# A change to a kernel

A Trainium2 kernel in raw Bass. Each change is traced through the code before it is run; then its result is given, and at the end why.

## The inputs

From the reference program:

~~~python
D_MODEL = 1024
BATCH = 1
SEQ = 256
DEPTH = 1
N_MIXERS = 4
HEAD_DIM = 64
N_Q_HEADS = D_MODEL // HEAD_DIM
N_KV_HEADS = 4
GQA_GROUP = N_Q_HEADS // N_KV_HEADS
ATTN_Q_DIM = N_Q_HEADS * HEAD_DIM
ATTN_KV_DIM = N_KV_HEADS * HEAD_DIM
ATTN_IN_DIM = ATTN_Q_DIM + 2 * ATTN_KV_DIM
SWA_WINDOW = 128
SWA_BLOCK = 128
MOBA_BLOCK = 256
MOBA_TOP_K = 3
MOBA_Q_CHUNK = 64
GLA_HEADS = 4
GLA_KEY_DIM = D_MODEL // (2 * GLA_HEADS)
GLA_VAL_DIM = D_MODEL // GLA_HEADS
GLA_GATE_RANK = 16
GLA_GATE_TEMP = 16.0
GLA_IN_DIM = 2 * GLA_HEADS * GLA_KEY_DIM + 2 * GLA_HEADS * GLA_VAL_DIM + GLA_GATE_RANK
HGRN_EXPAND = 128
HGRN_HEADS = D_MODEL // HGRN_EXPAND
HGRN_KEY_DIM = HGRN_EXPAND
HGRN_VAL_DIM = D_MODEL // HGRN_HEADS
HGRN_IN_DIM = 4 * D_MODEL
LIN_CHUNK = 64
D_FF = ((8 * D_MODEL + 3 * 256 - 1) // (3 * 256)) * 256
RMS_EPS = 1e-6
DEPTH_2 = 2
N_EVEN = (DEPTH_2 + 1) // 2
N_ODD = DEPTH_2 // 2
A_WIDTH = D_MODEL // 2
A_HEADS = 4
A_HEAD_DIM = A_WIDTH // A_HEADS
C_NOPE = 64
def setup_inputs(seed=0):
    out = dict(first_inputs(seed))
    for name, value in second_inputs(seed + 1).items():
        if name != "x":
            out[name + "_2"] = value
    return out
def setup_inputs(seed=0):
    import zlib
    import numpy as np
    out = dict(_drawn_inputs(seed))
    spreads = {}
    factors = {'norm_mix': 3.932,
     'norm_ffn': 3.049,
     'ab_norm_2': 3.131,
     'ab_head_g_2': 8.0,
     'ab_v_g_2': 6.694,
     'ab_bs_2': 6.406,
     'c_norm_2': 8.0,
     'c_q_g_2': 8.0,
     'c_kv_g_2': 8.0,
     'ffn_norm_2': 2.67,
     'final_norm_2': 2.84}
    for name, (base, spread) in spreads.items():
        noise = np.random.default_rng([zlib.crc32(name.encode()), seed]).standard_normal(out[name].shape)
        drawn = base * np.exp(spread * noise) if base else spread * noise
        out[name] = __import__('jax').numpy.asarray(drawn.astype(out[name].dtype))
    for name, factor in factors.items():
        out[name] = (out[name] * factor).astype(out[name].dtype)
    return out
~~~

## The kernel

This version passes the check below. Parts that the changes do not touch are left out, as marked.

~~~python
import math
from contextlib import ExitStack
import concourse.bass as bass
from concourse import mybir
F32 = mybir.dt.float32
F32R = mybir.dt.float32r
I32 = mybir.dt.int32
ALU = mybir.AluOpType
ACT = mybir.ActivationFunctionType
AX = mybir.AxisListType.X
P = 128
SEQ = 256
NT = SEQ // P
DM = 1024
# ... lines 15 to 28 left out
CH, CN, CR, CV = 16, 64, 32, 64
CD = CN + CR
QL, KVL = 384, 256
CIN = QL + KVL + CR
QUADS = CH // 4
PAIRS = CH // 2
SCALE = CD ** -0.5
HALF = CR // 2
# ... lines 37 to 42 left out
def weight_schedule():
# ... lines 44 to 46 left out
    at = [0]
    sched = {}
# ... lines 49 to 73 left out
    at[0] = 0
# ... lines 75 to 89 left out
    for n in (KVL + CR, KVL + CR, QL, QL):
# ... lines 91 to 93 left out
    for _ in range(QUADS):
        add("c_uq", (QL // P, 4 * CD))
# ... lines 96 to 99 left out
def build(nc, t_in, out):
    sched, n_chunks, plain_slot = weight_schedule()
    order = [c for phase in sched.values() for c in phase]
    ctx = ExitStack()
    with ctx:
# ... lines 105 to 113 left out
        x_norm = sb("x_norm", [P, NT, DM])
# ... lines 115 to 120 left out
        swap = sb("swap", [P, P])
# ... lines 122 to 147 left out
        used = [0]
        def take(parts, *shape):
            n = math.prod(shape)
            a = arena[0:parts, used[0]:used[0] + n]
            used[0] += n
            assert used[0] <= ARENA, used[0]
            if len(shape) == 1:
                return a
            names = "abcd"[:len(shape)]
            return a.rearrange(f"p ({' '.join(names)}) -> p {' '.join(names)}",
                               **{names[i]: shape[i] for i in range(len(shape))})
# ... lines 159 to 161 left out
        used[0] = 0
# ... lines 163 to 178 left out
        assert used[0] <= ARENA - P
        used[0] = 0
# ... lines 181 to 188 left out
        num_at = used[0]
# ... lines 190 to 210 left out
        used[0] = 5168
        both_gains = take(P, DM)
        used[0] = num_at
        ab_junk = take(P, NT, DM)
        used[0] = num_at
# ... lines 216 to 219 left out
        g4 = x_norm[0:AH, 0, :].rearrange("p (k t) -> p k t", k=4)
        g_am = x_norm[0:AH, 1, :].rearrange("p (k t) -> p k t", k=4)
        g_nM = x_norm[0:AH, 0, 0:2 * SEQ].rearrange("p (d t) -> p d t", d=2)
        used[0] = 0
        c_qn = take(P, CH // 2, SEQ)
        c_kn = take(P, CH // 2, SEQ)
        c_v = take(P, NT, CH * CV)
        c_qr = take(P, QUADS, SEQ)
        c_kr = take(P, SEQ)
        c_cs = take(P, 2, SEQ)
        c_p = take(P, 2, 2, NT * SEQ)
        pT_at = used[0]
        c_pT = take(P, 2, 2, 2, SEQ)
        c_gain = take(P, QL + KVL)
        c_krt = take(P, 4, NT, HALF)
        c_kr4 = take(P, NT, 4, CR)
        c_ss = take(P, NT, 2)
        c_ms = take(P, NT, 2)
        c_rs = take(P, NT, 2)
        c_var = take(P, NT)
        c_ev = take(P, NT)
        c_r = take(P, NT)
        c_nm = take(P, PAIRS, 2, NT)
# ... lines 243 to 249 stand in the diff
        c_of = x_norm[:, 0, 512:1024]
        c_rdx = x_norm[:, 1, 0:512].rearrange("p (t h e) -> p t h e", t=NT, h=4)
        psum = ctx.enter_context(nc.psum_tensor("bank", [P, 8, 512], F32))
        bank = [psum[:, i] for i in range(8)]
        S = {n: ctx.enter_context(nc.semaphore(n)) for n in (
            "hi_done lo_done mm_done acc_done head_loaded head_hi head_lo x0_loaded x1_loaded sinks_loaded small_loaded ws_loaded pos_loaded "
            "gain_loaded cgain_loaded consts_ready dist_step "
            "resid_ready ssq_ready rstd_ready xn_ready t_psum xTh_ready xTl_ready "
            "params_psum params_ready wsT_psum wsT_ready rope_angle rope_ready "
            "act_chain dve_chain pool_chain ab_uh ab_ul ab_r2_ready ab_rc_ready ab_diag_ready ab_R_psum ab_scaled "
            "warm_ready gain_rows_loaded gain_cols_psum gain_cols_ready "
            "head1_loaded head2_loaded head_t head_xh head_xl swa_rb_ready swa_R_psum swap_ready "
            "ff1_sg ff1_h ff1_t ff1_hi ff1_lo ff2_t ff2_relu ff2_h ff2_hi ff2_lo "
            "swa_q_ready swa_k_ready swa_v_ready swa_scores swa_biased swa_nmax swa_probs swa_pt_psum "
            "swa_pt_ready swa_sinks_ready swa_normed swa_o_psum swa_oh_ready swa_ol_ready "
            "g_raw_ready g4_loaded g_abs_ready g_ln_ready g_rows_ready g_cols_psum g_cols_ready g_em_ready "
            "qk_padded conv_begun conv_ready qk_ready v1_ready u_ready vb_ready sig_ready "
# ... lines 267 to 269 left out
            "c_vh c_vl c_v_psum c_v_ready c_k_psum c_k_ready c_qn_psum c_qn_ready c_raw_ready c_swap_psum c_rope_ready "
            "c_krT_psum c_krT_ready c_scores c_nmax c_probs c_pt_psum c_pt_ready c_rden_ready c_rdx_ready c_R_psum c_R_ready "
            "c_o_psum c_of_ready c_oh c_ol "
            "out_stored"
        ).split()}
        loaded = [ctx.enter_context(nc.semaphore(f"slot{s}_loaded")) for s in range(SLOTS)]
        block = ctx.enter_context(nc.Block())
        ffn_phases = ("ffn2a", "ffn2b")
        AB_OUT_ORDER = (2, 3, 0, 1)
        ab_slot = (4, 5, 6, 7, 0, 1, 2, 3)
        AB_BANK = (4, 5, 6, 7, 0, 1, 2, 3, 4, 6, 7, 6, 7)
        phase_of_norm = {1: "swa_out", 2: "ffn1", 4: "ab_out", 5: "ffn2a", 6: "c_out", 7: "ffn2b"}
        additions = {n: i for i, n in enumerate(phase_of_norm)}
        LATENTS = ((0, 1), (0, 0), (1, 1), (1, 0))
        LAT_COLS = (slice(0, QL), slice(QL, QL + KVL))
        LAT_TILES = (slice(0, 3), slice(3, 5))
        LAT_BANK = (1, 0, 3, 2)
        V_BANK = ((4, 6), (5, 4))
# ... lines 288 to 294 stand in the diff
        DEFERRED = (4, 6)
        UNSCALED = (2, 3, 4, 5, 6)
        rstd_turn = {nt: i + 1 for i, nt in enumerate(nt for nt in norm_order if nt[0] not in UNSCALED)}
        SWA_PT_BANK = ((2, 3, 2), (2, 3, 2), (2, 3, 2), (2, 0, 1))
        HALF_D = (slice(0, DM // 2), slice(DM // 2, DM))
        def half_turn(n, t, j):
            return 2 * turn[n, t] - 1 + j
        def xn_turn(n, t, j):
            return 2 * xn_order.index((n, t)) + 1 + j - 2 * NT
        def quarter(first, second, t, q):
            i = 4 * t + q
            return S[(first, second)[i % 2]], i // 2 + 1
        def quarter_bank(q):
            return bank[q][:, 0:2 * P]
        def latent_psum(i):
            t, j = LATENTS[i]
            k = LAT_TILES[j]
# ... lines 312 to 321 left out
        def raw_values(ch):
            return mixed(ch, CN + CV, slice(CN, CN + CV))
        def raw_nope(ch):
            return mixed(ch, CN + CV if ch.shape[0] == 2 else CD, slice(0, CN))
        def raw_rope(ch):
            return mixed(ch, CD, slice(CN, CD))
# ... lines 328 to 331 left out
        def rope_part(ring, ch):
            return grouped(ring, ch, CN, CR)
        def score_bank(p, e):
            return 4 + 2 * (p % 2) + e
# ... lines 336 to 338 left out
        def _(sp):
# ... lines 340 to 363 left out
            for i, ch in zip((5, 4, 0, 1, 2, 3), sched["swa_in"]):
                if ch.index == 0:
                    for q, done in enumerate((S["head_loaded"], S["head1_loaded"], S["head2_loaded"], loaded[ch.slot])):
                        k = slice(2 * q, 2 * q + 2)
# ... lines 368 to 415 left out
            for i, ch in enumerate(sched["c_in"]):
                at, half = ((QL, KVL + CR), (0, QL))[i // 2], slice(4 * (i % 2), 4 * (i % 2) + 4)
# ... lines 418 to 420 left out
            for i, ch in enumerate(sched["c_uq"]):
# ... lines 422 to 427 left out
            for t in range(NT):
                for j in range(2):
                    sp.wait_ge(S["xn_ready"], xn_turn(7, t, j))
                    sp.dma_start(o[:, t, HALF_D[j]], x_norm[:, t, HALF_D[j]]).then_inc(S["out_stored"], 16)
# ... lines 432 to 435 left out
        def _(pool):
# ... lines 437 to 516 left out
            def group_rstd(sumsq, ready, count=1, at=slice(0, 8)):
# ... lines 518 to 526 left out
            for p in range(2):
                group_rstd("h_sumsq", "h_rstd", p + 1, slice(4 * p, 4 * p + 4))
# ... lines 529 to 541 left out
            for n in range(QUADS):
# ... lines 543 to 548 left out
        def _(act):
# ... lines 550 to 556 left out
            def high(ch, it=0, stride=0):
# ... lines 558 to 560 left out
                act.activation(view(w_hi, ch), view(w_raw, ch), ACT.Copy).then_inc(S["hi_done"], 1)
            def high_half(ch, half):
                if half == 0:
                    act.wait_ge(loaded[ch.slot], 16 * (ch.use + 1))
                    act.wait_ge(S["mm_done"], ch.prev + 1)
                ins = act.activation(view(w_hi, ch)[:, half], view(w_raw, ch)[:, half], ACT.Copy)
                if half:
                    ins.then_inc(S["hi_done"], 1)
# ... lines 569 to 572 left out
            def sum_squares(n, t, js=(0, 1)):
                for j in js:
                    if n == 0:
                        act.wait_ge(S[("x0_loaded", "x1_loaded")[t]], 16)
                    elif n == 3:
# ... lines 578 to 585 left out
                    aside = (ab_junk if n == 2 else squares if n in UNSCALED else x_norm)[:, t, HALF_D[j]]
                    act.activation(aside, x_res[:, t, HALF_D[j]], ACT.Square, scale=DM ** -0.5,
                                   accum_out=ssq[:, t, j:j + 1]).then_inc(S["ssq_ready"], 1)
            def transposed_high(n, t, halves=(0, 1)):
                for half in halves:
                    act.wait_ge(S["t_psum"], 4 * n + 2 * t + half + 1)
                    act.activation(xT_hi[:, t, 4 * half:4 * half + 4, :].rearrange("p k c -> p (k c)"),
                                   bank[2 * t + half][:], ACT.Copy).then_inc(S["xTh_ready"], 1)
# ... lines 594 to 604 left out
            def scaled_high(t, q):
                act.wait_ge(*quarter("head_t", "t_psum", t, q))
                for i in range(2):
                    k = 2 * q + i
                    last = act.activation(xT_hi[:, t, k, :], quarter_bank(q)[:, i * P:(i + 1) * P], ACT.Copy,
                                          scale=gain_cols[:, k:k + 1])
                last.then_inc(quarter("head_xh", "xTh_ready", t, q)[0], 1)
            def head_high(ch, at, ready, done):
                act.wait_ge(ready, 16)
                act.activation(view(w_hi, ch)[:, at], view(w_raw, ch)[:, at], ACT.Copy).then_inc(done, 1)
# ... lines 615 to 617 left out
            for q, ready in enumerate((S["head_loaded"], S["head1_loaded"], S["head2_loaded"], loaded[0])):
                scaled_high(0, q)
                head_high(c[0], slice(2 * q, 2 * q + 2), ready, S["hi_done"] if q == 3 else S["head_hi"])
            for q in range(4):
                scaled_high(1, q)
            for half in range(2):
                head_high(c[1], slice(4 * half, 4 * half + 4), loaded[1], S["hi_done"] if half else S["head_hi"])
# ... lines 625 to 631 left out
            for t in range(NT):
                last = act.activation(swa_v[:, t], bank[5][:, t * CW:(t + 1) * CW], ACT.Copy, scale=rstd[:, t:t + 1])
# ... lines 634 to 644 left out
            def swa_transposed(g, u):
# ... lines 646 to 648 left out
                act.activation(swa_pT[:, g % 2, 4 * u:4 * u + 4, :].rearrange("p a b -> p (a b)"),
                               bank[SWA_PT_BANK[g][u]][:], ACT.Copy).then_inc(S["swa_pt_ready"], 1)
            def swa_operand(g):
                act.wait_ge(S["swa_o_psum"], g + 1)
                act.activation(xT_hi[:, :, 2 * g:2 * g + 2, :], bank[3][:].rearrange("p (k t c) -> p t k c", t=NT, k=2),
                               ACT.Copy).then_inc(S["swa_oh_ready"], 1)
# ... lines 655 to 690 left out
            def hidden_high(i, it=0, buf=0):
                act.wait_ge(S["ff1_h"], i + 1 + it)
                act.activation(ff_hi[buf][:], ff_h[:], ACT.Copy).then_inc(S["ff1_hi"], 1)
            def first_hidden_high(transposed, count, ready):
                act.wait_ge(S[transposed], count)
                act.activation(ff_hi[0][:], bank[2][:].rearrange("p (a b) -> p a b", a=2), ACT.Copy).then_inc(S[ready], 1)
# ... lines 697 to 721 left out
            def plain_high(t):
                for half in range(2):
                    act.wait_ge(S["t_psum"], 4 * 2 + 2 * t + half + 1)
                    act.activation(uT_hi[:, t, 4 * half:4 * half + 4, :].rearrange("p k c -> p (k c)"),
                                   bank[2 * t + half][:], ACT.Copy).then_inc(S["ab_uh"], 1)
            def scaled_high(t, half):
                act.wait_ge(S["ab_scaled"], 2 * t + half + 1)
                act.activation(xT_hi[:, t, 4 * half:4 * half + 4, :].rearrange("p k c -> p (k c)"),
                               bank[2 * t + half][:], ACT.Copy).then_inc(S["xTh_ready"], 1)
            def mixing_values():
                act.wait_ge(S["mm_done"], c[1].index + 1)
                for t in range(NT):
                    act.activation(ab_v1[:, t, :, 0:AD], bank[4 + t][:].rearrange("p (a b) -> p a b", a=AH),
                                   ACT.Copy, scale=ab_rc[:, t:t + 1]).then_inc(S["v1_ready"], 1)
# ... lines 736 to 740 left out
            def token_factors():
                act.wait_ge(S["ab_rc_ready"], NT)
                for t in range(NT):
                    last = act.activation(ab_diag[:, t], ident[:], ACT.Copy, scale=ab_rc[:, t:t + 1])
# ... lines 745 to 771 left out
            for i in range(4):
                ch = c[5 + i]
                act.wait_ge(S["mm_done"], ch.index + 1)
                act.activation(ab_pad[:, 2 * i:2 * i + 2, 2:2 + SEQ], pairs(5 + i), ACT.Copy).then_inc(S["qk_padded"], 1)
                for f in range(2):
                    j = 8 * (CONV // 2) + 2 * i + f
                    last = act.activation(ab_cv[:, 2 * i + f], pairs(5 + i)[:, f], ACT.Copy, scale=pcols[:, j:j + 1])
# ... lines 779 to 799 left out
            def numerators(h):
                for d in range(2):
                    act.wait_ge(S["num_psum"], 2 * h + d + 1)
                    act.activation(ab_num[:, d, h], bank[4 + d][:, 0:2 * (AD + 1)].rearrange("p (t v) -> p t v", t=NT),
                                   ACT.Copy).then_inc(S["num_ready"], 1)
            def full_high(j):
                act.wait_ge(S["ab_full"], j + 1)
                k = ab_slot[j]
                act.activation(xT_hi[:, :, k, :], ab_cv[:, j, :].rearrange("p (t c) -> p t c", t=NT),
                               ACT.Copy).then_inc(S["ab_hi"], 1)
# ... lines 810 to 881 left out
            def latent_squares(i):
# ... lines 883 to 890 left out
                act.activation(x_norm[:, t, a], bank[4 + 2 * t + 1 - j][:, 0:a.stop - a.start], ACT.Square,
                               scale=(QL, KVL)[j] ** -0.5, accum_out=c_ss[:, t, j:j + 1]).then_inc(S["c_ssq"], 1)
            def latent_high(i):
                act.wait_ge(S["c_t_psum"], i + 1)
                t, k, src = latent_psum(i)
                act.activation(xT_hi[:, t, k, :], src, ACT.Copy).then_inc(S["c_xh"], 1)
            def high_values(ch):
                act.wait_ge(loaded[ch.slot], 16 * (ch.use + 1))
                act.wait_ge(S["mm_done"], ch.prev + 1)
                act.activation(headed(value_part(w_hi, ch), CV), raw_values(ch), ACT.Copy).then_inc(S["c_vh"], 1)
            def high_keys(ch):
                act.activation(headed(nope_part(w_hi, ch), CN), raw_nope(ch), ACT.Copy).then_inc(S["hi_done"], 1)
                split[0] += 1
            def high_queries(ch):
                act.wait_ge(loaded[ch.slot], 16 * (ch.use + 1))
                act.wait_ge(S["mm_done"], ch.prev + 1)
                act.activation(headed(nope_part(w_hi, ch), CN), raw_nope(ch), ACT.Copy)
                act.activation(headed(rope_part(w_hi, ch), CR), raw_rope(ch), ACT.Copy).then_inc(S["hi_done"], 1)
                split[0] += 1
            def values(count, i, t):
                act.wait_ge(S["c_v_psum"], count)
                act.activation(c_v[:, t, i * 512:(i + 1) * 512], bank[V_BANK[i][t]][:], ACT.Copy).then_inc(S["c_v_ready"], 1)
            def query_tiles(n):
                act.wait_ge(S["c_qn_psum"], n + 1)
                act.activation(c_qn[:, 2 * n:2 * n + 2, :].rearrange("p a b -> p (a b)"), bank[QN_BANK[n]][:],
# ... lines 916 to 922 stand in the diff
            high_values(kv[0])
            latent_high(0)
            latent_high(1)
            high_values(kv[1])
            latent_squares(2)
            high_keys(kv[0])
            latent_squares(3)
            latent_high(2)
            high_keys(kv[1])
            act.wait_ge(S["c_cs_psum"], 1)
            act.activation(c_cs.rearrange("p a b -> p (a b)"), bank[1][:], ACT.Copy, scale=-SCALE).then_inc(S["c_cs_ready"], 1)
            values(1, 0, 0)
            values(2, 1, 0)
            latent_high(3)
            high_queries(q[0])
            values(3, 0, 1)
            high_queries(q[1])
            values(4, 1, 1)
            high_queries(q[2])
            query_tiles(0)
            high_queries(q[3])
            query_tiles(1)
            rope_raw(0)
            act.wait_ge(S["c_krT_psum"], 1)
            act.activation(c_kr, bank[4][:, 0:SEQ], ACT.Copy).then_inc(S["c_krT_ready"], 1)
# ... lines 948 to 954 stand in the diff
                    act.wait_ge(S["c_pt_psum"], p - 1)
                for e in range(2):
                    h = 2 * p + e
                    for t in range(NT):
                        at = slice(t * SEQ, (t + 1) * SEQ)
                        act.activation(c_p[:, p % 2, e, at], bank[score_bank(p, e)][:, at], ACT.Exp, scale=-1.0,
                                       bias=c_nm[:, p, e, t:t + 1], accum_out=c_sum[:, t, h:h + 1]).then_inc(S["c_probs"], 1)
            def denominators(n):
                act.wait_ge(S["c_R_psum"], n + 1)
                if n:
                    act.wait_ge(S["c_of_ready"], n)
                act.activation(c_R, bank[1][:], ACT.Copy).then_inc(S["c_R_ready"], 1)
# ... lines 967 to 980 stand in the diff
            output_high(QUADS - 1)
            high_upto(o[3].index + 1)
            for ch in o[:2]:
                high_upto(ch.index + 1 + SLOTS)
            c = sched["ffn2b"]
            enter_deferred(5, 6, c[2].index + 1)
            squared_relu(1, 0)
            sum_squares(7, 0)
            sum_squares(7, 1)
        @block.vector
        def _(dve):
            chain = [0]
            def step(ins):
                chain[0] += 1
                ins.then_inc(S["dve_chain"], 1)
                dve.wait_ge(S["dve_chain"], chain[0])
            dve.memset(warm, 0.0).then_inc(S["warm_ready"], 1)
# ... lines 998 to 1002 left out
            def low_half(ch, half):
                if half == 0:
                    dve.wait_ge(S["hi_done"], ch.index + 1)
                ins = dve.tensor_tensor(view(w_lo, ch)[:, half], view(w_raw, ch)[:, half],
                                        view(w_hi, ch)[:, half].bitcast(F32), ALU.subtract)
                if half:
                    ins.then_inc(S["lo_done"], 1)
# ... lines 1010 to 1019 left out
            def transposed_low(n, t, halves=(0, 1)):
                for half in halves:
                    dve.wait_ge(S["xTh_ready"], 4 * n + 2 * t + half + 1)
                    k = slice(4 * half, 4 * half + 4)
# ... lines 1024 to 1026 left out
            def add_residual(n, t, js=(0, 1)):
                for j in js:
# ... lines 1029 to 1036 left out
                    elif n - 1 in DEFERRED:
# ... lines 1038 to 1042 left out
            def enter(use, n, second, then):
                def part(half):
                    dve.wait_ge(S["hi_done"], second.index + 1)
                    k = slice(4 * half, 4 * half + 4)
# ... lines 1047 to 1050 left out
                normalise(n, 0, x_norm)
# ... lines 1052 to 1056 left out
                normalise(n, 1, x_norm)
                transposed_low(use, 1)
                low_upto(then)
            def gained(n, t, j):
# ... lines 1061 to 1063 left out
                dve.tensor_tensor(x_norm[:, t, d], x_res[:, t, d], gain[:, n % 2, d], ALU.mult).then_inc(S["xn_ready"], 1)
            def enter_deferred(use, n, then, second=None):
                def part(half):
                    if half == 0:
                        dve.wait_ge(S["hi_done"], second.index + 1)
                    k = slice(4 * half, 4 * half + 4)
# ... lines 1070 to 1126 left out
            for q in range(4):
                scaled_low(0, q)
                if q < 3:
                    head_low(c[0], slice(2 * q, 2 * q + 2), S["head_hi"], q + 1, S["head_lo"])
                else:
                    head_low(c[0], slice(6, 8), S["hi_done"], 1, S["lo_done"])
            for q in range(4):
                scaled_low(1, q)
            head_low(c[1], slice(0, 4), S["head_hi"], 4, S["head_lo"])
            head_low(c[1], slice(4, 8), S["hi_done"], 2, S["lo_done"])
            split[0] = 2
            dve.wait_ge(S["consts_ready"], 1)
            for a in range(2):
                dve.tensor_copy(swap.rearrange("p (j a i) -> p j a i", a=2, i=HALF)[:, :, a],
# ... lines 1141 to 1147 left out
            for half in range(2):
                h = slice(64 * half, 64 * half + 64)
# ... lines 1150 to 1176 left out
            def swa_maxima(g):
                hs = slice(4 * g, 4 * g + 4)
# ... lines 1179 to 1192 left out
            def swa_operand(g):
                dve.wait_ge(S["swa_oh_ready"], g + 1)
                k = slice(2 * g, 2 * g + 2)
# ... lines 1196 to 1269 left out
            def both_gained(t, j):
                d = HALF_D[j]
                dve.wait_ge(S["resid_ready"], 4 * additions[2] + 2 * t + j + 1)
                dve.tensor_tensor(x_norm[:, t, d], x_res[:, t, d], both_gains[:, d], ALU.mult).then_inc(S["xn_ready"], 1)
# ... lines 1274 to 1277 left out
            def plain_low(t, halves=(0, 1)):
                for half in halves:
                    dve.wait_ge(S["ab_uh"], 2 * t + half + 1)
                    k = slice(4 * half, 4 * half + 4)
# ... lines 1282 to 1332 left out
            def gate_rows():
# ... lines 1334 to 1336 left out
                ways = (slice(None), slice(None, None, -1))
# ... lines 1338 to 1394 left out
            def sumsq_of_outputs(p):
                hs = slice(2 * p, 2 * p + 2)
# ... lines 1397 to 1417 left out
            def normalised_outputs(p):
                hs = slice(2 * p, 2 * p + 2)
# ... lines 1420 to 1501 left out
            def latent_norm(i):
# ... lines 1503 to 1505 left out
                dve.scalar_tensor_tensor(out=x_norm[:, t, a], in0=bank[4 + 2 * t + 1 - j][:, 0:a.stop - a.start],
# ... lines 1507 to 1512 left out
            def rope_key(t):
                x1, x2 = bank[4 + 2 * t][:, KVL:KVL + HALF], bank[4 + 2 * t][:, KVL + HALF:KVL + CR]
# ... lines 1515 to 1522 left out
                dve.tensor_tensor(c_kr4[:, t, :, HALF:CR], c_krt[:, 2, t:t + 1].broadcast_to(four),
# ... lines 1524 to 1535 left out
            def low_queries(ch):
# ... lines 1537 to 1539 left out
                dve.tensor_tensor(headed(rope_part(w_lo, ch), CR), raw_rope(ch), headed(rope_part(w_hi, ch), CR).bitcast(F32),
                                  ALU.subtract).then_inc(S["lo_done"], 1)
                split[0] += 1
            def key_tiles(i, m):
# ... lines 1544 to 1548 left out
                dve.tensor_copy(c_kn[:, at:at + 2, :].rearrange("p a b -> p (a b)"),
# ... lines 1550 to 1552 left out
            def rope_cos(j):
                dve.wait_ge(S["c_raw_ready"], j + 1)
                dve.tensor_tensor(c_qr[:, 2 * j:2 * j + 2, :], bank[QR_BANK[j]][:].rearrange("p (a b) -> p a b", a=2),
                                  turned(0), ALU.mult)
            def rope_sin(j):
                dve.wait_ge(S["c_swap_psum"], j + 1)
                tmp = c_tmp.rearrange("p (a b) -> p a b", a=2)
                step(dve.tensor_tensor(tmp, bank[SWAP_BANK[j]][:].rearrange("p (a b) -> p a b", a=2), turned(1), ALU.mult))
                q = c_qr[:, 2 * j:2 * j + 2, :]
                dve.tensor_tensor(q, q, tmp, ALU.add).then_inc(S["c_rope_ready"], 1)
            q, o = sched["c_uq"], sched["c_out"]
# ... lines 1564 to 1568 left out
            latent_low(1)
            low_values(1)
            latent_norm(2)
            rope_key(1)
            low_keys(0)
            latent_low(2)
            latent_norm(3)
            low_keys(1)
            latent_low(3)
            low_queries(q[0])
            key_tiles(0, 0)
            key_tiles(0, 1)
            low_queries(q[1])
            key_tiles(1, 0)
            key_tiles(1, 1)
            low_queries(q[2])
            dve.wait_ge(S["c_cs_ready"], 1)
            low_queries(q[3])
# ... lines 1587 to 1593 stand in the diff
                dve.tensor_reduce(c_nm[:, p].rearrange("p e t -> p (e t)"), psum[:, b:b + 2].rearrange("p b (t k) -> p (b t) k", t=NT),
                                  axis=AX, op=ALU.min).then_inc(S["c_nmax"], 1)
            def reciprocals(n):
                dve.wait_ge(S["c_probs"], 8 * (n + 1))
                hs = slice(4 * n, 4 * n + 4)
# ... lines 1599 to 1604 stand in the diff
            def output(n):
                dve.wait_ge(S["c_o_psum"], 2 * n + 2)
                dve.wait_ge(S["c_R_ready"], n + 1)
                if n:
                    dve.wait_ge(S["c_ol"], n)
                dve.tensor_tensor(c_of, bank[0][:], c_R, ALU.mult).then_inc(S["c_of_ready"], 1)
            def output_low(n):
                dve.wait_ge(S["c_oh"], n + 1)
                k = slice(2 * n, 2 * n + 2)
# ... lines 1614 to 1634 stand in the diff
            c = sched["c_out"]
            low_upto(c[3].index + 1)
            low_upto(c[0].index + 1 + SLOTS)
            low_upto(c[1].index + 1 + SLOTS)
            enter_deferred(5, 6, sched["ffn2b"][2].index + 1)
            squared_relu(1, 0)
            for t in range(NT):
                add_residual(7, t)
                normalise(7, t, x_norm)
        @block.tensor
        def _(pe):
            def product(out, sh, sl, mh, ml, first, last):
                pe.matmul(out, sh, mh, start=first, stop=False)
                pe.matmul(out, sh, ml, start=False, stop=False)
                return pe.matmul(out, sl, mh, start=False, stop=last)
            def arrived(ch, it=0, stride=0):
                pe.wait_ge(S["lo_done"], ch.index + 1 + it * stride)
            def feature_major(ch, dst, between=None):
# ... lines 1653 to 1665 left out
            def token_major(ch, dst, kts=KT, k0=0, ts=(0, 1), tile0=None, low_count=None, at=()):
                hi, lo = view(w_hi, ch), view(w_lo, ch)
                for t in ts:
# ... lines 1669 to 1680 left out
            def accumulate(ch, stat_hi, stat_lo, first=False, end=False, ts=(0, 1), js=(0, 1), phase_end=False, norm=None,
                           done=(1, 1)):
                hi, lo = view(w_hi, ch), view(w_lo, ch)
                for t in ts:
                    for j in js:
                        if norm and (t, j) == ((1, 0) if norm in UNSCALED else (1, 1)):
                            transpose_tile(0, norm)
                        for k in range(2):
                            last = product(bank[4 + 2 * t + j][:], stat_hi(t, k), stat_lo(t, k),
                                           hi[:, k, 512 * j:512 * j + 512], lo[:, k, 512 * j:512 * j + 512],
                                           first and k == 0, end and k == 1)
# ... lines 1692 to 1695 left out
            def operand_out(ch, i, **more):
                arrived(ch)
                accumulate(ch, lambda t, k: xT_hi[:, t, 2 * i + k, :], lambda t, k: xT_lo[:, t, 2 * i + k, :], **more)
            def transpose_tile(t, n=None, halves=(0, 1)):
                for half in halves:
                    if n is not None:
                        pe.wait_ge(S["xn_ready"], xn_turn(n, t, half))
                    for k in range(4):
                        kk = 4 * half + k
                        last = pe.transpose(bank[2 * t + half][:, k * P:(k + 1) * P],
                                            x_norm[:, t, kk * P:(kk + 1) * P], ident[:])
# ... lines 1707 to 1738 left out
            def by_tile(ch, dst, **more):
                def visit(t, low_count=None, at=()):
                    if t == 0:
                        arrived(ch)
                    token_major(ch, dst, ts=(t,), low_count=low_count, at=at, **more)
# ... lines 1744 to 1802 left out
            def swa_scores(g, half):
# ... lines 1804 to 1810 left out
                for qs, ks, cs in ((slice(0, P), slice(0, P), slice(0, P)), (slice(P, SEQ), slice(0, SEQ), slice(P, SWA_COLS))):
                    for e in range(2):
                        at = slice(64 * e, 64 * e + 64)
# ... lines 1814 to 1850 left out
            def out_part(i, t, j, **more):
# ... lines 1852 to 1854 left out
                operand_out(o[i], i, ts=(t,), js=(j,), first=i == 0, end=i == 3, phase_end=i == 3, **more)
# ... lines 1856 to 1907 left out
            first, second = by_tile(c[0], halves(0)), by_tile(c[1], halves(1))
            first(0, low_count=4 + 1)
            second(0, at=((4, lambda: transpose_tile(1, 1, (0,))), (6, lambda: transpose_tile(1, 1, (1,)))))
            first(1, low_count=4 + 3)
            second(1)
            gate(c[2], 1, between=hidden_transposes("ff1_h", 1, "ff1_t"))
            down(c[3], 0, first=True)
# ... lines 1915 to 1925 left out
            down(c[-2], N1 - 2, ts=(0,))
            down(c[-1], N1 - 1, buf=1, ts=(0,), end=True, phase_end=True)
            down(c[-2], N1 - 2, ts=(1,))
            down(c[-1], N1 - 1, buf=1, ts=(1,), end=True, phase_end=True, norm=3)
# ... lines 1930 to 2048 left out
            operand_out(o[0], AB_OUT_ORDER[0], first=True, ts=(1,), done=None)
            pe.wait_ge(S["num_ready"], 8)
            operand_out(o[0], AB_OUT_ORDER[0], first=True, ts=(0,), done=(0, 1))
            pe.wait_ge(S["ab_lo"], 4)
            operand_out(o[1], AB_OUT_ORDER[1], ts=(0,))
            outputs_T(1)
            operand_out(o[1], AB_OUT_ORDER[1], ts=(1,))
            for t in range(NT):
                if t == 0:
                    pe.wait_ge(S["ab_lo"], 6)
                operand_out(o[2], AB_OUT_ORDER[2], ts=(t,))
                if t == 0:
                    pe.wait_ge(S["ab_lo"], 8)
                operand_out(o[3], AB_OUT_ORDER[3], ts=(t,), end=True, phase_end=True, norm=4)
# ... lines 2063 to 2070 left out
            def squared_relu(f, use, n):
# ... lines 2072 to 2074 left out
                down2(f, c[2], 0, 0, first=True)
# ... lines 2076 to 2083 left out
                for t in range(NT):
                    down2(f, c[-2], N2 - 2, 0, ts=(t,))
                    down2(f, c[-1], N2 - 1, 1, ts=(t,), end=True, phase_end=True, norm=(5, None)[f])
# ... lines 2087 to 2109 left out
            def latent_transposes(i):
                pe.wait_ge(S["c_cn_ready"], i + 1)
                t, k, dst = latent_psum(i)
                for kk in range(k.start, k.stop):
                    last = pe.transpose(dst[:, kk - k.start, :], x_norm[:, t, kk * P:(kk + 1) * P], ident[:])
# ... lines 2115 to 2131 left out
            def feature_tile(dst, hi, lo, tiles, j):
                for k in range(tiles.stop - tiles.start):
                    kk = tiles.start + k
                    last = product(dst.rearrange("p (t c) -> p t c", t=NT), hi[:, k, j * P:(j + 1) * P], lo[:, k, j * P:(j + 1) * P],
                                   xT_hi[:, :, kk, :], xT_lo[:, :, kk, :], k == 0, kk == tiles.stop - 1)
                return last
            def keys(i):
                ch = sched["c_ukv"][i]
                arrived(ch)
                hi, lo = nope_part(w_hi, ch), nope_part(w_lo, ch)
                for m in range(2):
                    for j in range(2):
                        last = feature_tile(bank[K_BANK[i][m]][:, j * SEQ:(j + 1) * SEQ], hi, lo, LAT_TILES[1], 2 * m + j)
                    last.then_inc(S["c_k_psum" if m == 0 else "mm_done"], 1)
            def queries(n):
                ch = sched["c_uq"][n]
                arrived(ch)
                hi, lo = nope_part(w_hi, ch), nope_part(w_lo, ch)
# ... lines 2150 to 2161 stand in the diff
            values(1, 0)
            pe.wait_ge(S["c_csT_ready"], 1)
            for w in range(2):
                for t in range(NT):
                    at = (2 * w + t) * P
                    last = pe.transpose(bank[1][:, at:at + P], c_csT[:, w, t].rearrange("p j a i -> p (j a i)"), ident[:])
            last.then_inc(S["c_cs_psum"], 1)
            pe.wait_ge(S["c_xl"], 3)
            values(0, 1)
            latent_transposes(3)
            pe.wait_ge(S["c_cs_ready"], 1)
            keys(0)
            pe.wait_ge(S["c_v_ready"], 1)
            values(1, 1)
            pe.wait_ge(S["c_v_ready"], 2)
            keys(1)
            pe.wait_ge(S["c_xl"], 4)
            pe.wait_ge(S["c_v_ready"], 3)
            queries(0)
            queries(1)
            pe.wait_ge(S["c_v_ready"], 4)
            for t in range(NT):
                last = pe.transpose(bank[4][:, t * P:(t + 1) * P], c_kr4[:, t].rearrange("p j e -> p (j e)"), ident[:])
            last.then_inc(S["c_krT_psum"], 1)
            pe.wait_ge(S["c_k_ready"], 2)
            queries(2)
            pe.wait_ge(S["c_k_ready"], 3)
            pe.wait_ge(S["swap_ready"], 2)
# ... lines 2190 to 2226 stand in the diff
                            at = (NT * k + t) * P
                            last = pe.transpose(bank[2 + e][:, at:at + P],
                                                c_p[:, p % 2, e, t * SEQ + k * P:t * SEQ + (k + 1) * P], ident[:])
                last.then_inc(S["c_pt_psum"], 1)
            def denominators(n):
                pe.wait_ge(S["c_rdx_ready"], n + 1)
                if n:
                    pe.wait_ge(S["c_R_ready"], n)
                for j in range(2):
                    for t in range(NT):
                        last = pe.transpose(bank[1][:, (2 * j + t) * P:(2 * j + t + 1) * P],
                                            c_rdx[:, t, 2 * j:2 * j + 2, :].rearrange("p h e -> p (h e)"), ident[:])
# ... lines 2239 to 2244 stand in the diff
                for k in range(2):
                    for e in range(2):
                        h = 2 * p + e
                        last = pe.matmul(bank[0][64 * e:64 * e + 64, j * SEQ:(j + 1) * SEQ], c_v[:, k, h * CV:(h + 1) * CV],
# ... lines 2249 to 2269 stand in the diff
            for t in range(NT):
                operand_out(o[2], 2, ts=(t,))
                operand_out(o[3], 3, ts=(t,), end=True, phase_end=True, norm=6)
            squared_relu(1, 5, 6)
INPUTS = ("x", "norm_mix", "norm_ffn", "swa_w_in", "swa_sinks", "swa_w_out", "ffn_w_gate_up", "ffn_w_down",
          "final_norm", "positions_2", "ab_norm_2", "ab_w_in_2", "ab_conv_2", "ab_gate_b_2", "ab_head_g_2",
          "ab_v_g_2", "ab_ws_2", "ab_bs_2", "ab_w_out_2", "c_norm_2", "c_w_in_2", "c_q_g_2", "c_kv_g_2",
          "c_w_uq_2", "c_w_ukv_2", "c_w_out_2", "ffn_norm_2", "ffn_w1_2", "ffn_w2_2", "final_norm_2")
def kernel(**inputs):
    import numpy as np
    import concourse.bacc as bacc
    from concourse.bass_utils import run_bass_kernel_spmd
    nc = bacc.Bacc("TRN2", target_bir_lowering=False, num_devices=1)
    arrays, t_in = {}, {}
    for name in INPUTS:
        a = np.ascontiguousarray(inputs[name])
        arrays[f"in_{name}"] = a
# ... lines 2287 to 2291 left out
~~~

## The check

Each version is built for the chip and then run in the instruction-level simulator with its race detector on. The run must end, and the outputs must be finite and agree with the reference within bounds. A version can fail by a data race, a semaphore race, a deadlock, NaN or inf, wrong values, a read of memory that it has not written, or a refusal by the build. The simulator fills memory that was never written with NaN and refuses most reads of bytes that still belong to an earlier tile.

## Change 1, to the kernel above

~~~diff
--- before.py
+++ after.py
@@ -243,7 +243,8 @@
         c_sum = take(P, NT, CH)
         c_rden = take(P, NT, CH)
         used[0] = pT_at
-        c_raw = take(P, 2, 2 * SEQ)
+        c_raw = (take(P, 2 * SEQ), x_norm[:, 1, 512:1024])
+        used[0] += 2 * SEQ
         c_tmp = take(P, 2 * SEQ)
         c_csT = take(P, 2 * NT * P).rearrange("p (w t j a i) -> p w t j a i", w=2, t=NT, j=4, a=2)
         c_R = x_norm[:, 0, 0:512]
@@ -288,7 +289,7 @@
         K_BANK = ((3, 1), (5, 0))
         QN_BANK = (6, 7, 3, 0)
         QR_BANK = (2, 1)
-        SWAP_BANK = (5, 2)
+        SWAP_BANK = (5, 0)
         norm_order = [(n, t) for n in range(8) for t in range(NT)]
         xn_order = [(n, t) for n in (0, 1, 3, 2, 4, 5, 6, 7) for t in range(NT)]
         turn = {nt: i + 1 for i, nt in enumerate(norm_order)}
@@ -916,7 +917,7 @@
                                ACT.Copy, scale=-SCALE).then_inc(S["c_qn_ready"], 1)
             def rope_raw(j):
                 act.wait_ge(S["mm_done"], sched["c_uq"][2 * j + 1].index + 1)
-                act.activation(c_raw[:, j], bank[QR_BANK[j]][:], ACT.Copy).then_inc(S["c_raw_ready"], 1)
+                act.activation(c_raw[j], bank[QR_BANK[j]][:], ACT.Copy).then_inc(S["c_raw_ready"], 1)
             kv, q, o = sched["c_ukv"], sched["c_uq"], sched["c_out"]
             latent_squares(0)
             latent_squares(1)
@@ -948,7 +949,6 @@
             high_upto(o[0].index + 1)
             query_tiles(2)
             query_tiles(3)
-            rope_raw(1)
             def probabilities(p):
                 act.wait_ge(S["c_nmax"], p + 1)
                 if p >= 2:
@@ -967,14 +967,16 @@
             def output_high(n):
                 act.wait_ge(S["c_of_ready"], n + 1)
                 act.activation(xT_hi[:, :, 2 * n:2 * n + 2, :], features(c_of), ACT.Copy).then_inc(S["c_oh"], 1)
-            for p in range(PAIRS):
-                probabilities(p)
-                if p >= 2 and p % 2 == 0:
-                    denominators(p // 2 - 1)
-                if p >= 3 and p % 2 == 1:
-                    output_high(p // 2 - 1)
-                if p in (1, 3):
-                    high_half(o[1], p // 2)
+            probabilities(0)
+            rope_raw(1)
+            probabilities(1)
+            high_half(o[1], 0)
+            high_half(o[1], 1)
+            for n in range(1, QUADS):
+                probabilities(2 * n)
+                probabilities(2 * n + 1)
+                denominators(n - 1)
+                output_high(n - 1)
             split[0] = o[1].index + 1
             denominators(QUADS - 1)
             high_upto(o[2].index + 1)
@@ -1587,7 +1589,6 @@
             rope_cos(0)
             rope_sin(0)
             low_upto(o[0].index + 1)
-            rope_cos(1)
             def maxima(p):
                 dve.wait_ge(S["c_scores"], p + 1)
                 b = score_bank(p, 0)
@@ -1599,6 +1600,8 @@
                 dve.reciprocal(c_rden[:, :, hs], c_sum[:, :, hs]).then_inc(S["c_rden_ready"], 1)
             def transposed_p(p):
                 dve.wait_ge(S["c_pt_psum"], p + 1)
+                if p == 1:
+                    dve.wait_ge(S["c_rope_ready"], 2)
                 if p >= 2:
                     dve.wait_ge(S["c_o_psum"], p - 1)
                 dve.tensor_copy(c_pT[:, p % 2].rearrange("p e k c -> p e (k c)"), psum[:, 2:4]).then_inc(S["c_pt_ready"], 1)
@@ -1614,21 +1617,23 @@
                 dve.tensor_tensor(xT_lo[:, :, k, :], features(c_of), xT_hi[:, :, k, :].bitcast(F32),
                                   ALU.subtract).then_inc(S["c_ol"], 1)
             maxima(0)
+            maxima(1)
+            rope_cos(1)
+            transposed_p(0)
             rope_sin(1)
-            maxima(1)
-            for p in range(PAIRS):
-                if p % 2:
-                    reciprocals(p // 2)
-                transposed_p(p)
-                if p >= 2 and p % 2 == 0:
-                    output(p // 2 - 1)
-                if p + 2 < PAIRS:
-                    maxima(p + 2)
-                if p >= 3 and p % 2 == 1:
-                    output_low(p // 2 - 1)
-                if p in (2, 4):
-                    low_half(o[1], p // 2 - 1)
+            for n in range(1, QUADS):
+                reciprocals(n - 1)
+                maxima(2 * n)
+                maxima(2 * n + 1)
+                transposed_p(2 * n - 1)
+                if n < 3:
+                    low_half(o[1], n - 1)
+                output(n - 1)
+                transposed_p(2 * n)
+                output_low(n - 1)
             split[0] = o[1].index + 1
+            reciprocals(QUADS - 1)
+            transposed_p(PAIRS - 1)
             output(QUADS - 1)
             low_upto(o[2].index + 1)
             output_low(QUADS - 1)
@@ -2150,12 +2155,18 @@
                 for j in range(2):
                     last = feature_tile(bank[QN_BANK[n]][:, j * SEQ:(j + 1) * SEQ], hi, lo, LAT_TILES[0], j)
                 last.then_inc(S["c_qn_psum"], 1)
+                if n < QUADS - 1:
+                    query_ropes(n)
+            def query_ropes(n):
+                ch = sched["c_uq"][n]
                 last = feature_tile(bank[QR_BANK[n // 2]][:, (n % 2) * SEQ:(n % 2 + 1) * SEQ], rope_part(w_hi, ch),
                                     rope_part(w_lo, ch), LAT_TILES[0], 0)
                 last.then_inc(S["mm_done"], 1)
             def swapped(j):
                 pe.wait_ge(S["c_raw_ready"], j + 1)
-                pe.matmul(bank[SWAP_BANK[j]][:], swap[:], c_raw[:, j], start=True, stop=True).then_inc(S["c_swap_psum"], 1)
+                if j:
+                    pe.wait_ge(S["c_qn_ready"], 4)
+                pe.matmul(bank[SWAP_BANK[j]][:], swap[:], c_raw[j], start=True, stop=True).then_inc(S["c_swap_psum"], 1)
             pe.wait_ge(S["c_xl"], 2)
             values(0, 0)
             latent_transposes(2)
@@ -2190,37 +2201,34 @@
             swapped(0)
             pe.wait_ge(S["c_k_ready"], 4)
             queries(3)
+            def ropes(n):
+                if n == 0:
+                    pe.wait_ge(S["c_krT_ready"], 1)
+                    pe.wait_ge(S["c_qn_ready"], 2)
+                else:
+                    pe.wait_ge(S["c_probs"], 8 * n)
+                if n % 2 == 0:
+                    pe.wait_ge(S["c_rope_ready"], n // 2 + 1)
+                for t in range(NT):
+                    for i in range(4):
+                        at = slice(CR * i, CR * i + CR)
+                        pe.matmul(bank[4 + i][:, t * SEQ:(t + 1) * SEQ], c_qr[at, n, t * P:(t + 1) * P], c_kr[at, :],
+                                  start=t == 0, stop=False)
             def scores(p):
-                if p == 0:
-                    pe.wait_ge(S["c_krT_ready"], 1)
-                    pe.wait_ge(S["c_qn_ready"], 1)
-                if p == 1:
-                    pe.wait_ge(S["c_qn_ready"], 2)
                 if p == 4:
                     pe.wait_ge(S["c_qn_ready"], 4)
-                if p in (0, 4):
-                    pe.wait_ge(S["c_rope_ready"], p // 4 + 1)
-                if p >= 2:
-                    pe.wait_ge(S["c_probs"], 4 * (p - 1))
                 for t in range(NT):
                     for e in range(2):
                         at = slice(64 * e, 64 * e + 64)
-                        pe.matmul(bank[score_bank(p, e)][:, t * SEQ:(t + 1) * SEQ], c_qn[at, p, t * P:(t + 1) * P], c_kn[at, p, :],
-                                  start=t == 0, stop=False)
-                for t in range(NT):
-                    for e in range(2):
-                        r = 64 * (p % 2) + 32 * e
-                        at = slice(r, r + 32)
-                        last = pe.matmul(bank[score_bank(p, e)][:, t * SEQ:(t + 1) * SEQ], c_qr[at, p // 2, t * P:(t + 1) * P],
-                                         c_kr[at, :], start=False, stop=t == NT - 1)
+                        last = pe.matmul(bank[score_bank(p, e)][:, t * SEQ:(t + 1) * SEQ], c_qn[at, p, t * P:(t + 1) * P],
+                                         c_kn[at, p, :], start=False, stop=t == NT - 1)
                 last.then_inc(S["c_scores"], 1)
             def transposed_p(p):
                 pe.wait_ge(S["c_probs"], 4 * (p + 1))
                 if p:
                     pe.wait_ge(S["c_pt_ready"], p)
                 else:
-                    pe.wait_ge(S["c_rope_ready"], 2)
-                    pe.wait_ge(S["c_qn_ready"], 4)
+                    pe.wait_ge(S["c_qn_ready"], 3)
                 for e in range(2):
                     for k in range(2):
                         for t in range(NT):
@@ -2239,6 +2247,8 @@
                 last.then_inc(S["c_R_psum"], 1)
             def outputs(p):
                 pe.wait_ge(S["c_pt_ready"], p + 1)
+                if p == 0:
+                    pe.wait_ge(S["c_rope_ready"], 2)
                 if p >= 2 and p % 2 == 0:
                     pe.wait_ge(S["c_of_ready"], p // 2)
                 j = p % 2
@@ -2249,21 +2259,28 @@
                                          c_pT[:, p % 2, e, k, :], start=k == 0, stop=k == 1)
                 last.then_inc(S["c_o_psum"], 1)
             o = sched["c_out"]
+            ropes(0)
             scores(0)
+            scores(1)
+            query_ropes(QUADS - 1)
+            transposed_p(0)
             swapped(1)
-            scores(1)
-            for p in range(PAIRS):
-                transposed_p(p)
-                if p + 2 < PAIRS:
-                    scores(p + 2)
-                elif p == PAIRS - 2:
-                    pe.wait_ge(S["c_ol"], 1)
-                    operand_out(o[0], 0, first=True, ts=(0,))
-                else:
-                    operand_out(o[0], 0, first=True, ts=(1,))
-                if p % 2:
-                    denominators(p // 2)
-                outputs(p)
+            for n in range(1, QUADS):
+                ropes(n)
+                scores(2 * n)
+                scores(2 * n + 1)
+                transposed_p(2 * n - 1)
+                outputs(2 * n - 2)
+                outputs(2 * n - 1)
+                denominators(n - 1)
+                transposed_p(2 * n)
+            transposed_p(PAIRS - 1)
+            denominators(QUADS - 1)
+            outputs(PAIRS - 2)
+            outputs(PAIRS - 1)
+            pe.wait_ge(S["c_ol"], 1)
+            for t in range(NT):
+                operand_out(o[0], 0, first=True, ts=(t,))
             for t in range(NT):
                 operand_out(o[1], 1, ts=(t,))
             pe.wait_ge(S["c_ol"], 4)
~~~

### Trace

1. Hunks in order.
 - `c_raw` becomes a pair: an arena piece of 512 words and `x_norm[:, 1, 512:1024]`. `used[0] += 2 * SEQ` skips 512 words.
 - `SWAP_BANK` becomes (5, 0).
 - ACT: `rope_raw(1)` sits between `probabilities(0)` and `(1)`; both halves of `o[1]` follow; then a loop over n=1..3.
 - DVE: `rope_cos(1)` and `rope_sin(1)` move around `transposed_p(0)`; `transposed_p(1)` gains a wait on `c_rope_ready`; the loop is per quad.
 - PE: `query_ropes` is split from `queries`; `swapped(1)` gains a `c_qn_ready` wait; `ropes(n)` writes banks 4..7 ahead of `scores`; `transposed_p(0)` waits less; `outputs(0)` waits `c_rope_ready` 2; the loop is per quad.

2. Arena layout. Before, `c_raw` took 1024 words at `pT_at`, then `c_tmp`. Now 512 + 512 skipped, then `c_tmp` at +1024 and `c_csT` at +1536, unchanged. `c_pT` buffer 0 is +0..1023 and buffer 1 is +1024..2047. So buffer 0 covers `c_raw[0]`, and buffer 1 covers `c_tmp` and `c_csT`.

3. Can DVE `transposed_p(0)` overwrite `c_raw[0]` too early? It waits `c_pt_psum` 1, raised by PE after `swapped(0)`, its only reader. Can `transposed_p(1)` overwrite `c_tmp`? It waits `c_rope_ready` 2, raised by the final add of `rope_sin(1)`. Both close.

4. Who else holds `x_norm[:, 1, 512:1024]`? `c_of` is tile 0 columns 512.., `c_R` tile 0 columns 0..511, `c_rdx` tile 1 columns 0..511. The latents use columns up to 640, so tile 1 columns 512..639 are read by `latent_transposes(2)`. `rope_raw(1)` waits `mm_done` for `q[3]`, a later PE matmul; the Trainium skill states that matmuls complete in program order. The bytes are written by ACT before `swapped(1)` reads them through `c_raw_ready` 2. Both pieces are [128, 512]. Closed.

5. The delayed `query_ropes(3)`: is its bank intact? `queries(2)` wrote bank 1 columns 0..255; `query_ropes(3)` starts a group in columns 256..511. The skill says a start clears bits, not data, so the first half survives. Nothing writes bank 1 between: `ropes(0)` and `scores(0)`, `scores(1)` write 4..7. Its operand `xT_hi` tiles 0..2 are overwritten first by `output_high(0)`, behind `c_o_psum`, a later PE signal. Weight slots are released by the `mm_done` that moved with the read.

6. Could delaying that `mm_done` deadlock ACT or DVE in the earlier `high_upto(o[0].index + 1)`? Its precise predecessor is on lines left out. Even if it were `q[3]`, PE reaches `query_ropes(3)` needing only `c_krT_ready` 1, `c_qn_ready` 2 and `c_rope_ready` 1, all issued before that call. No cycle.

7. Banks at `ropes(0)`. Bank 4 was read by the `c_kr` copy: `c_krT_ready` 1. Bank 5 by `rope_sin(0)`: `c_rope_ready` 1. Banks 6 and 7 by `query_tiles(0)`, `(1)`: `c_qn_ready` 2. All waited. For n>=1, `c_probs` 8n means all four banks were exponentiated, and each exponent had waited `c_nmax`, so DVE reads are over too.

8. Values of scores. Head 4n+i goes to bank 4+i with rows 32i; `score_bank(2n+i//2, i%2)` gives the same bank, and the old `r` = 64(p%2)+32e equals 32i. `start=t == 0` clears the bank, t=1 overwrites columns 256.., then `scores` adds with start False. The sum is the same as before in another order.
 Do different row tiles meet in one bank? Bank 5 gets rows 32..63 from `ropes`, then rows 64..127. But `ropes` runs on 32 rows and `scores` on 64, and the collision error that the PSUM page reports as measured between two TensorE writes is for different row tiles of one tiling mode. Bank 6 (rows 64..95, then 0..63) differs in mode the same way. Banks 4 and 7 do too.

9. `transposed_p(0)` writes banks 2 and 3. Bank 3 held `QN_BANK[2]`: `c_qn_ready` 3. Bank 2 held `QR_BANK[0]`, read by `rope_raw(0)` and `rope_cos(0)`, covered by `c_rope_ready` 1 in `ropes(0)`. The old reason for waiting 2, `SWAP_BANK[1]`=2, is gone. `swapped(1)` writes bank 0, which held `QN_BANK[3]`: `c_qn_ready` 4. `outputs(0)` overwrites it after `c_rope_ready` 2. Bank 1 is next written by `denominators(0)`, after `outputs(0)`, so after `rope_cos(1)`.

10. First progress by hand. PE: scores 0, 1, `query_ropes(3)`. DVE: maxima 0, 1, then waits raw 2. ACT: `probabilities(0)`, `rope_raw(1)`. PE: `transposed_p(0)` at probs 4, `swapped(1)` at raw 2. DVE: `rope_cos(1)`, `transposed_p(0)`, `rope_sin(1)`. ACT: `probabilities(1)` gives probs 8, then both `o[1]` halves.
 n=1: PE `ropes(1)` at 8, scores 2 and 3, `transposed_p(1)` at pt_ready 1. DVE reciprocals(0), maxima 2 and 3, `transposed_p(1)` (pt_psum 2), `low_half`, satisfied by `hi_done`. PE outputs 0, 1, `denominators(0)`. ACT probabilities 2 (pt_psum 1), 3 (pt_psum 2), R. DVE `output(0)`; ACT `output_high(0)`. PE `transposed_p(2)` at probs 12, pt_ready 2; DVE copies it with c_o_psum 1, then `output_low(0)`.

11. n=2: `ropes(2)` at probs 16 and rope 2 (quads 2, 3 now written); `scores(4)` at qn 4; `transposed_p(3)` at pt_ready 3; `outputs(2)` at of_ready 1; `outputs(3)` at pt_ready 4; `denominators(1)` at R_ready 1. DVE `output(1)` needs o_psum 4, R_ready 2, c_ol 1: all available.
 n=3 and tail: `probabilities(7)` needs pt_psum 6, given by `transposed_p(5)`. PE `transposed_p(7)` needs probs 32, pt_ready 7; DVE reaches `transposed_p(6)` after `output(2)`, whose R comes from `denominators(2)`. DVE then does reciprocals(3), `transposed_p(7)` (o_psum 6), `output(3)` (o_psum 8, R_ready 4, c_ol 3). No cycle.

12. Does `operand_out(o[1], 1)` lack a wait for `c_ol` 2? PE waits only 1 explicitly. But `outputs(6)` waited of_ready 3, raised by `output(2)`, which waits `c_ol` 2. That closes it. Output banks 4..7 are free since probs 32.

13. Weighing: no fault follows. The riskiest new access is the reuse of bank 0 for the second swap, closed by `c_qn_ready` 4 before it and `c_rope_ready` 2 in `outputs(0)` after it. The forecast is a pass, with residual risk in the unprinted Pool and slot lines.

Verdict before the run: it passes the check (chance of passing: 88 in 100).

### Result

The version passed the check.

## Why change 1 passed

A near version deadlocked:

~~~text
DeadlockException: Deadlock detected!
simulate(): machine quiescent with 24 timeline(s) still parked — deadlock:
  core 0 I-1231: parked on SemWait { wait: SyncWait { sync_type: semaphore, id: 247, ant_name: Some("c_of_ready"), wait_mode: sem_ge_imm, wait_value: Some(2), wait_reg: None }, receive_overhead_ns: 8 }
  core 0 I-2218: parked on SemWait { wait: SyncWait { sync_type: semaphore, id: 100, ant_name: Some("hi_done"), wait_mode: sem_ge_imm, wait_value: Some(104), wait_reg: None }, receive_overhead_ns: 7 }
[cut]
~~~

From that version to this one:

~~~diff
--- before.py
+++ after.py
@@ -971,4 +971,6 @@
             rope_raw(1)
             probabilities(1)
+            high_half(o[1], 0)
+            high_half(o[1], 1)
             for n in range(1, QUADS):
                 probabilities(2 * n)
@@ -976,6 +978,4 @@
                 denominators(n - 1)
                 output_high(n - 1)
-                if n < 3:
-                    high_half(o[1], n - 1)
             split[0] = o[1].index + 1
             denominators(QUADS - 1)
@@ -1627,6 +1627,6 @@
                 maxima(2 * n + 1)
                 transposed_p(2 * n - 1)
-                if n >= 2:
-                    low_half(o[1], n - 2)
+                if n < 3:
+                    low_half(o[1], n - 1)
                 output(n - 1)
                 transposed_p(2 * n)
~~~

The order could most easily break in how the `o[1]` weights are split between ACT and DVE. `high_half` raises `hi_done` only under `if half:`, that is after half 1. `low_half` waits `hi_done` at `ch.index + 1` already at half 0. So DVE cannot start the first half until ACT has finished both.

In the near version ACT ran `high_half(o[1], n - 1)` after `output_high(n - 1)`, so half 1 came behind `output_high(1)`, which waits `c_of_ready` 2. DVE ran `low_half(o[1], 0)` at n=2 ahead of `output(1)`, the instruction that raises `c_of_ready` to 2. Each waited on the other. The two lines printed before the cut show these waits: `c_of_ready` at 2 and `hi_done` at 104. That 104 is `o[1].index + 1` is likely, since the indices are not printed.

In this version both `high_half` calls stand before the quad loop, right after `probabilities(1)`, and depend on no `c_of_ready`. DVE's `low_half(o[1], 0)` at n=1 then waits on an increment that no DVE output gates, and half 1 at n=2 has no wait of its own. The rule comes from the code: a wait must not precede, on its own queue, the instruction its producer needs. The simulator pass says nothing of the chip.

The trace in hindsight. The forecast was right. Step 10 decided it: it places "then both `o[1]` halves" before the loop and finds `low_half` "satisfied by `hi_done`". It does not say that `hi_done` rises only after half 1, and step 13 ranks bank 0 as the riskiest place, so in step 10 the ordering that failed in the near version got only those two phrases.

Step 6 and the slot release in step 5 rest partly on left-out lines; the pass settles their deadlock doubt in the simulator. Step 8 on the row tiles in banks 5 and 6 rests on their different tiling modes; no chip run of this kernel is shown.

To carry over. When split work moves between two queues, find which half carries the increment and which half carries the wait, then check that the producer's last half does not sit behind a wait that the consumer satisfies only later in its own order.
